# A change to a kernel

A Trainium2 kernel in raw Bass. Each change is traced through the code before it is run; then its result is given, and at the end why.

## The inputs

From the reference program:

~~~python
D_MODEL = 1024
BATCH = 1
SEQ = 512
DEPTH = 2
CHUNK = 64
Q_BLOCK = 128
HEAD_DIM = 64
N_HEADS_TOTAL = D_MODEL // HEAD_DIM
N_HEADS_B = N_HEADS_TOTAL // 4
N_HEADS_A = (N_HEADS_TOTAL - N_HEADS_B) // 2
N_HEADS_C = N_HEADS_TOTAL - N_HEADS_A - N_HEADS_B
DIFF_QK_DIM = HEAD_DIM // 2
DIFF_V_DIM = HEAD_DIM
WIDTH_A = N_HEADS_A * HEAD_DIM
WIDTH_B = N_HEADS_B * DIFF_V_DIM
WIDTH_C = N_HEADS_C * HEAD_DIM
B_QK_WIDTH = N_HEADS_B * 2 * DIFF_QK_DIM
D_MIX = WIDTH_A + WIDTH_B + WIDTH_C
IN_COLS = 3 * WIDTH_A + 2 * B_QK_WIDTH + WIDTH_B + 3 * WIDTH_C
LEFT_CHUNKS = 8
BAND = (LEFT_CHUNKS + 1) * CHUNK
REL_CLIP = 128
D_FF = 2816
NORM_EPS = 1e-6
NEG_INF = -1e30
FFN_RESIDUAL_WEIGHT = 0.5
N_META = 16
GROUP_HEAD_DIM = 64
D_MIX_2 = D_MODEL
ATTN_HEADS = 8
ATTN_HEAD_DIM = 64
D_ATTN = ATTN_HEADS * ATTN_HEAD_DIM
D_CONV = D_MIX_2 // 4
D_SC = D_MIX_2 - D_ATTN - D_CONV
CONV_KERNEL = 31
SC_KERNEL = 3
FFN_KERNEL = 3
RMS_EPS = 1e-6
LN_EPS = 1e-5
D_IN = sum(IN_SPLITS)
def setup_inputs(seed=0):
    out = dict(first_inputs(seed))
    for name, value in second_inputs(seed + 1).items():
        if name != "x":
            out[name + "_2"] = value
    return out
def setup_inputs(seed=0):
    import zlib
    import numpy as np
    out = dict(_drawn_inputs(seed))
    spreads = {}
    factors = {'diff_lambda_q1': 2.984,
     'diff_lambda_k1': 7.104,
     'a_dw_b_2': 4.28,
     'a_ln_g_2': 2.871,
     'a_ln_b_2': 8.0}
    for name, (base, spread) in spreads.items():
        noise = np.random.default_rng([zlib.crc32(name.encode()), seed]).standard_normal(out[name].shape)
        drawn = base * np.exp(spread * noise) if base else spread * noise
        out[name] = __import__('jax').numpy.asarray(drawn.astype(out[name].dtype))
    for name, factor in factors.items():
        out[name] = (out[name] * factor).astype(out[name].dtype)
    return out
~~~

## The kernel

This version passes the check below. Parts that the changes do not touch are left out, as marked.

~~~python
import math
from contextlib import ExitStack
import concourse.bass as bass
from concourse import mybir
F32 = mybir.dt.float32
F32R = mybir.dt.float32r
ALU = mybir.AluOpType
ACT = mybir.ActivationFunctionType
AX = mybir.AxisListType
P = 128
D = 1024
KD = D // P
FF = 2816
KF = FF // P
SEQ = 512
META = 16
LEAD = 4
LAYERS = 2
PAIR = 2 * P
# ... lines 20 to 31 left out
KINDS = "AAABBCCC"
# ... lines 33 to 40 left out
B_SCALE = 32.0 ** -0.5
# ... lines 42 to 60 left out
QB = 5
# ... lines 62 to 145 left out
LN_STEP = 13
# ... lines 147 to 196 left out
    return sum(k is not None for st in STEPS2[:step] for k in st.sums)
KIND = ["F1", "M1", "F1"] * LAYERS + ["M2", "F2"] * LAYERS
LAYER = [g // 3 for g in range(3 * LAYERS)] + [g // 2 for g in range(2 * LAYERS)]
NSTAGES = len(KIND)
LATE = [[2, 3] if k[0] == "M" else [3] for k in KIND]
OFF = [META if k[1] == "1" else 0 for k in KIND[:-1]] + [META - LEAD]
IN = [[(0, SEQ // 2), (SEQ // 2, SEQ // 2)] if k[1] == "1" else [(0, QTM), (QTM, QTM)] for k in KIND[:-1]]
OUT = IN[:-1] + [[(0, META + SEQ // 2), (META + SEQ // 2, SEQ // 2)]]
# ... lines 205 to 212 left out
OUTS = running([4 - len(m) + 2 * len(m) for m in LATE])
ADDS = running([{"F1": 6, "F2": 5, "M1": 7, "M2": 7}[k] for k in KIND])
# ... lines 215 to 217 left out
def post(g, h):
    return 4 * g + 2 + h + 1
class Chain:
    def __init__(self, eng, sem):
        self.eng, self.sem = eng, sem
# ... lines 223 to 229 left out
def program(nc, I, out):
    with ExitStack() as ctx:
        def sb(name, shape, dt=F32):
            return ctx.enter_context(nc.sbuf_tensor(name, shape, dt))
        def sem(name):
            return ctx.enter_context(nc.semaphore(name))
        TM = SEQ + META
        x = sb("x", [P, KD, TM])
        with nc.sbuf_tensor("thi", [P, 4, KD // 2, SEQ // 2], F32R) as thi:
# ... lines 239 to 243 left out
        with nc.sbuf_tensor("wsum", [P, 1024], F32) as wsum:
# ... lines 245 to 247 left out
        SS = sb("S", [P, 6, TM + META])
        S = [SS[:, i, :] for i in range(6)]
        r = sb("r", [P, TM])
        par = sb("par", [P, PAR_COLS])
        ident = sb("ident", [P, P])
        ones = sb("ones", [P, SEQ])
# ... lines 254 to 268 left out
        ps = ctx.enter_context(nc.psum_tensor("ps", [P, 8, 512], F32))
        xin = y[:, :, :].rearrange("p k t -> p (k t)")[:, 0:4 * D].rearrange("p (a d) -> p a d", a=4)
        sq = S[0:2]
        tt = S[2:4]
        acc = S[4]
        bc = S[5]
        area = ExitStack()
        xout = area.enter_context(nc.sbuf_tensor("xout", [P, 4, D], F32))
# ... lines 277 to 282 left out
        def ab(name, shape, dt=F32):
            return area.enter_context(nc.sbuf_tensor(name, shape, dt))
# ... lines 285 to 317 left out
        m2.vt16 = [ab(f"m2_vt16{i}", [P, 2 * META]) for i in range(2)]
        m2.v = [ab(f"m2_v{i}", [P, 4, P]) for i in range(2)]
        m2.v16 = [ab(f"m2_v16{i}", [2 * META, P]) for i in range(2)]
# ... lines 321 to 323 left out
        m2.pt16 = [ab(f"m2_pt16{i}", [2 * META, P]) for i in range(2)]
# ... lines 325 to 365 left out
        metain = ab("metain", [META, D])
# ... lines 367 to 397 left out
        def edge_semaphores():
            s = Record()
            s.part_done = sem("part_done")
            s.out_free = sem("out_free")
            s.norm_sums = sem("norm_sums")
            s.norm_log = sem("norm_log")
            s.norm_made = sem("norm_made")
            s.x_new = sem("x_new")
            s.x_hi = sem("x_hi")
            s.x_lo = sem("x_lo")
            s.x_squared = sem("x_squared")
            s.x_summed = sem("x_summed")
# ... lines 410 to 415 stand in the diff
            s.o_lo_out = sem(f"{b}_o_lo_out")
            s.slopes = sem(f"{b}_slopes")
            s.b_act_steps = sem(f"{b}_b_act_steps")
            s.b_summed = sem(f"{b}_b_summed")
            s.b_logged = sem(f"{b}_b_logged")
# ... lines 421 to 474 left out
        s_ot, s_oh, s_oc, s_out = sem("s_ot"), sem("s_oh"), sem("s_oc"), sem("s_out")
        CR = 2
        b1 = Stack(
            n=1, s=first_semaphores("b1",
                                    semaphores("b1")), T=SEQ, off=META, nh=1, TW=P, NT=4, GL=2 * FFN_GRAN + MIX1_GRAN,
# ... lines 480 to 483 left out
        last = Stack(
            n=2, s=b2.s, T=LEAD + SEQ, off=META - LEAD, nh=2, TW=b2.TW, NT=b2.NT, GL=b2.GL, evf_layer=b2.evf_layer,
# ... lines 486 to 496 left out
        def load_raw(sp, b, g, slot, src, shape):
# ... lines 498 to 500 left out
            sp.dma_start(dst, src.rearrange("(k p) c -> p k c", p=P)).then_inc(b.s.weights_landed[slot], 16)
        def split_hi(act, b, g, g2, slot, n=1024, into=None):
# ... lines 503 to 506 left out
            act.activation(into[:, 0:n], raw[slot][:, 0:n], ACT.Copy).then_inc(b.s.weights_hi, 1)
# ... lines 508 to 516 left out
        def tile_mm(pe, b, bank, slot, wcol, hi, lo, first, last):
            wh, wl = (whi[slot], wlo[slot]) if isinstance(slot, int) else slot
            wh, wl = wh[:, wcol:wcol + P], wl[:, wcol:wcol + P]
            for n, (t0, w) in enumerate(halves(b)):
                o = ps[:, bank + n, 0:w]
                pe.matmul(o, wh, hi[:, t0:t0 + w], start=first, stop=False)
# ... lines 523 to 525 left out
        def home(g, m, q):
# ... lines 527 to 530 left out
            if m not in LATE[g] or (KIND[g][0] == "F" and q < 2):
# ... lines 532 to 542 left out
        def sum_bank(g, what):
            if what == "post 0":
                return 0
            n = {"post 1": 0, "pre 0": 1, "pre 1": 2}[what]
            return {"F1": (1, 3, 1), "M1": (6, 4, 6), "M2": (1,), "F2": (1,), None: (4,)}[
                KIND[g] if g < NSTAGES else None][n]
# ... lines 549 to 551 left out
        def ycols(g, h):
            t0, w = OUT[g][h]
# ... lines 554 to 557 left out
        def part_mm(pe, o, wh, wl, hi, lo, first, last):
            pe.matmul(o, wh, hi, start=first, stop=False)
            pe.matmul(o, wh, lo, start=False, stop=False)
            return pe.matmul(o, wl, hi, start=False, stop=last)
        def pe_post_sum(pe, g, h):
            t0, w = OUT[g][h]
# ... lines 564 to 571 stand in the diff
            if g > 0:
                pe.wait_ge(e.norm_log, post(g - 1, 1))
            if KIND[g][1] == "1":
                pe.matmul(ps[:, sum_bank(g, f"pre {h}"), 0:w], ones[:, 0:P], y[:, 0, c0:c0 + w],
                          start=True, stop=True).then_inc(e.norm_sums, 1)
                return
            for i in range(2):
                ins = pe.matmul(spare(g, h)[:, i, :], ones[:, 0:P], y[:, 0, c0 + i * (w // 2):c0 + (i + 1) * (w // 2)],
                                start=True, stop=True)
            ins.then_inc(e.norm_sums, 1)
        def pe_first(pe, b, g, gb, tiles):
# ... lines 583 to 592 left out
            for h, (t0, w) in enumerate(IN[g]):
                pe.wait_ge(e.out_free, max(OUTS[g] - 1 + h, 0))
# ... lines 595 to 612 left out
                if h == 0:
# ... lines 614 to 616 left out
                    if g == 0:
                        pe.wait_ge(e.x_new, 7)
# ... lines 619 to 625 left out
        def act_norm(act, idx, bank, dst, bias=None):
            act.wait_ge(e.norm_sums, idx)
            src, log = (ps[:, bank, 0:dst.shape[1]], dst) if isinstance(bank, int) else (
                bank, dst.rearrange("p (a t) -> p a t", a=2))
            act.activation(log, src, ACT.Ln, bias=eps[:, :] if bias is None else bias,
                           scale=1.0 / D).then_inc(e.norm_log, 1)
            act.wait_ge(e.norm_log, idx)
            act.activation(dst, dst, ACT.Exp, scale=-0.5).then_inc(e.norm_made, 1)
        def act_post_norm(act, g, h):
            t0, w = OUT[g][h]
            act_norm(act, post(g, h), sum_bank(g, "post 0") if h == 0 else sum_bank(g + 1, "post 1"),
                     bc[:, t0:t0 + w], 0.0 if KIND[g] == "F1" else None)
        def act_pre_norm(act, g, h):
            t0, w = IN[g][h]
            act_norm(act, pre(g, h), sum_bank(g, f"pre {h}") if KIND[g][1] == "1" else spare(g, h), r[:, t0:t0 + w])
            if KIND[g] == "F1":
                act.activation(ye[:, t0:t0 + w], ps[:, sum_bank(g, f"pre {h}"), 0:w], ACT.Copy,
                               bias=EPS * EPS * D / P, scale=EPS / P).then_inc(e.eps_made, 1)
        def act_x_hi(act, g, col, h, p):
            t0, w = IN[g][h]
            c0, _ = xcols(g, h)
            act.wait_ge(e.x_new, 8 * g + 4 * h + p + 1)
            for c in (2 * p, 2 * p + 1):
                ins = act.activation(xhi[:, c, t0:t0 + w], x[:, c, c0:c0 + w], ACT.Copy, scale=gain(col, LAYER[g], c))
            ins.then_inc(e.x_hi, 1)
        def act_x_square(act, g, h, p):
            c0, w = xcols(g, h)
            act.activation(y[:, 2 * p:2 * p + 2, c0:c0 + w], x[:, 2 * p:2 * p + 2, c0:c0 + w],
                           ACT.Square).then_inc(e.x_squared, 1)
        def dve_x_lo(dve, g, col, h, p):
            t0, w = IN[g][h]
            c0, _ = xcols(g, h)
            dve.wait_ge(e.x_hi, 8 * g + 4 * h + p + 1)
            for c in (2 * p, 2 * p + 1):
                ins = dve.scalar_tensor_tensor(out=xlo[:, c, t0:t0 + w], in0=x[:, c, c0:c0 + w],
# ... lines 661 to 664 left out
        def dve_x_sum(dve, g, h, ch):
            c0, w = xcols(g, h)
            dve.wait_ge(e.x_squared, 8 * g + 4 * h + 4)
            for n in (4, 2):
                a = y[:, 0:n, c0:c0 + w]
                ch(dve.tensor_tensor(a, a, y[:, n:2 * n, c0:c0 + w], ALU.add))
                ch.wait()
            dve.tensor_tensor(y[:, 0, c0:c0 + w], y[:, 0, c0:c0 + w], y[:, 1, c0:c0 + w],
                              ALU.add).then_inc(e.x_summed, 1)
        def pool_y(pool, b, g):
            def add(dst, src):
                pool.tensor_tensor(dst, dst, src, ALU.add).then_inc(e.y_summed, 1)
            n, done = 1, ADDS[g]
            for m in range(LATE[g][0]):
                for o in range(2):
                    if m + o == 0:
                        continue
                    pool.wait_ge(e.y_squared, 8 * g + 2 * m + o + 1)
                    pool.wait_ge(e.y_summed, done)
                    add(acc[:, 0:b.T], sq[o][:, 0:b.T])
                    done += 1
            if KIND[g] == "F1":
                pool.wait_ge(e.eps_made, 2 * KIND[:g + 1].count("F1"))
                pool.wait_ge(e.y_summed, done)
                add(acc[:, 0:b.T], ye[:, 0:b.T])
            if KIND[g][0] == "M":
                for h in range(2):
                    t0, w = OUT[g][h]
                    pool.wait_ge(e.y_squared, 8 * g + 5 + 2 * h)
                    for o in range(2):
                        pool.wait_ge(e.y_summed, done)
                        add(acc[:, t0:t0 + w], sq[o][:, t0:t0 + w])
                        done += 1
        def act_yevac(act, b, g, m, post_col):
            for o in range(2):
                c = 2 * m + o
                if c > 2:
                    act.wait_ge(e.y_summed, ADDS[g] + c - 2)
                dst = acc if c == 0 else sq[c % 2]
                act.activation(tview(b, dst[:, 0:b.T]), pview(b, obank(g, m, o)),
                               ACT.Square).then_inc(e.y_squared, 1)
            for o in range(2):
                c = 2 * m + o
                ins = act.activation(tview(b, y[:, c, OFF[g]:OFF[g] + b.T]), pview(b, obank(g, m, o)), ACT.Copy,
                                     scale=gain(post_col, LAYER[g], c))
            ins.then_inc(e.out_free, 1)
        def act_ypart(act, b, g, gb, nq, m, h, post_col):
            t0, w = OUT[g][h]
            y0, _ = ycols(g, h)
            if h == 0:
                act.wait_ge(e.part_done, PARTS[g] + LATE[g].index(m) + 1)
            else:
                act.wait_ge(b.s.granules_done, gb + nq * (m + 1) + CR)
            if KIND[g][0] == "F":
                act.wait_ge(e.y_summed, ADDS[g] + 5)
            else:
                act.wait_ge(e.y_summed, ADDS[g] + 3 + (2 * h + 2 if m == 3 else 0))
# ... lines 722 to 743 stand in the diff
                dve.wait_ge(e.norm_made, post(g, h))
                dve.wait_ge(e.out_free, OUTS[g + 1] - (1 - h) * len(LATE[g]))
                def t2(p):
                    return tt[p % 2][:, 0:2 * w].rearrange("p (a t) -> p a t", a=2)
                def scaled(p):
# ... lines 749 to 754 stand in the diff
                    ch.wait()
                    dve.tensor_tensor(x2, x2, t2(p), ALU.add).then_inc(e.x_new, 1)
                    if p < 3:
                        scaled(p + 1)
                    if h == 0 and p == 1 and third is not None:
# ... lines 760 to 767 stand in the diff
                dve_x_sum(dve, g + 1, 0, ch)
                next_lo(dve, g + 1, 3)
                dve_x_sum(dve, g + 1, 1, ch)
                next_lo(dve, g + 1, 4)
        def sp_first(sp, b, f, up_rows):
# ... lines 773 to 785 left out
        def sp_ffn(sp, b, l, f, first=False):
            def up_rows(i, q):
                W = f.gate if q < 2 else f.up
                return W[bass.ds(l * D + (q % 2) * 512, 512), bass.ds(i * PAIR + f.upoff * (q // 2), PAIR)]
            if first:
# ... lines 791 to 795 left out
            with sp.Fori(2 if first else 0, UP_ITERS) as i:
                for q in range(4):
                    load_raw(sp, b, f.gb(l) + 4 * i + q, q % 2, up_rows(i, q), (4, PAIR))
            for m in range(DOWN_PAIRS):
                for q, k in enumerate(DOWN_Q):
                    src = f.down[bass.ds(l * FF + q * 512, k * P), m * PAIR:(m + 1) * PAIR]
                    load_raw(sp, b, f.gb(l) + UP_GRAN + 6 * m + q, q % 2, src, (k, PAIR))
        def pe_up_granule(pe, b, l, f, i, q, between=None):
            g = f.gb(l) + 4 * i + q
            pe.wait_ge(b.s.weights_split, g + 1 + CR)
            first = q % 2 == 0
            if first:
                pe.wait_ge(b.s.hidden_free, f.ev(l) + 2 * i + q // 2 + 1)
            apart = isinstance(i, int) and i == 0 and not b.conv
            for o in range(2):
                if o == 1 and between is not None:
                    between()
                for kk in range(4):
# ... lines 814 to 821 left out
                    ins = tile_mm(pe, b, bank, q % 2, wcol,
                                  xhi[:, k, :], xlo[:, k, :], first and kk == 0, not first and kk == 3)
            ins.then_inc(b.s.granules_done, 1)
        def pe_strassen(pe, b, l, f, i, q, count):
# ... lines 826 to 843 left out
            for a in range(2):
                kp = 2 * (q % 2) + a
                for bank, h, first, last, wt, mv in (
# ... lines 847 to 853 left out
                    ins = part_mm(pe, ps[:, b0 + bank, h * hw:h * hw + hw], *wt, *mv,
                                  s2 == 0 and a == 0 and first, s2 == 1 and a == 1 and last)
            ins.then_inc(b.s.granules_done, 1)
        def pe_out(pe, b, g, gb, qs, hi, lo, ready=None, second=None, begun=0):
            nq = len(qs)
            for m in range(begun, LATE[g][0]):
                if m == 1 and second is not None:
                    second()
                if m == 2:
                    pe.wait_ge(e.out_free, OUTS[g] + 1)
# ... lines 864 to 874 left out
        def pe_late(pe, b, g, gb, qs, hi, lo):
            nq = len(qs)
            whole = 2 if KIND[g][0] == "F" else 0
            def tile(h, m, q, k, o):
                t0, w = OUT[g][h]
# ... lines 880 to 884 left out
            for q in range(whole):
                m = LATE[g][0]
                if q == 0:
                    pe.wait_ge(e.out_free, OUTS[g] + m - 1)
# ... lines 889 to 894 left out
            for h in range(2):
                n = 0
                for m in LATE[g]:
                    if h == 0 and not whole:
                        pe.wait_ge(e.out_free, OUTS[g] + m - 1)
# ... lines 900 to 934 left out
        def act_ffn(act, b, g, f):
# ... lines 936 to 945 left out
            def sums_hi(count, q):
                act.wait_ge(b.s.sums_made, STRASSEN_GRAN * n + count)
                act.activation(sumhi[q % 2][:, :], wsum[:, :], ACT.Copy).then_inc(b.s.sums_hi, 1)
# ... lines 949 to 952 left out
            def blocks_hi(i, q, count):
                act.wait_ge(b.s.weights_landed[q % 2], 16 * (f.gb2(l) + 2 * i + q // 2) + 16)
                act.wait_ge(b.s.granules_done, gb + 4 * i + q + 1)
                act.activation(blocks(whi[q % 2]), blocks(raw[q % 2]), ACT.Copy).then_inc(b.s.weights_hi, 1)
                sums_hi(count, q)
            def corner(i):
                act.wait_ge(b.s.granules_done, gb + 4 * i + 4 + CR)
                act.wait_ge(b.s.hidden_free, f.ev(l) + 2 * i + 1 + CR)
                act.activation(S[0][:, SEQ // 2:SEQ], ps[:, 4, 0:SEQ // 2], ACT.Copy).then_inc(b.s.corner_out, 1)
# ... lines 962 to 966 left out
            def t_hi(*cs):
                for c in cs:
                    j = T_ORDER[c]
                    act.wait_ge(b.s.t_made, 4 * n + c + 1)
                    act.activation(thi[:, j, :, :], tsum[:, j, :, :], ACT.Copy).then_inc(b.s.t_hi, 1)
# ... lines 972 to 977 left out
            def hidden(i):
# ... lines 979 to 981 left out
                for o in range(2):
                    act.wait_ge(b.s.hidden_done, f.hb(l) + 2 * i + o + 1)
                    act.activation(hhi[:, bass.ds(2 * i + o, 1), 0:b.T].rearrange("p a t -> p (a t)"),
                                   S[4 + o][:, 0:b.T], ACT.Copy).then_inc(b.s.hidden_hi, 1)
# ... lines 986 to 1004 left out
            else:
# ... lines 1006 to 1036 left out
                if g == 0:
                    act.wait_ge(s_revd, 16)
                    b0 = rev_dram[0:1, P - 1:P]
                    src = bass.AP(tensor=b0.tensor, offset=b0.offset, ap=[[640, 12], [-1, P], [1, SEQ]])
                    act.dma_start(tbias_dram, src).then_inc(s_tbias, 16)
# ... lines 1042 to 1057 left out
        def act_out(act, b, g, gb, gb2, qs, first=2):
# ... lines 1059 to 1341 left out
        def dve_out(dve, b, g, gb, qs, ch, first=2):
# ... lines 1343 to 1349 left out
            factor = 0.5 if KIND[g] == "F1" else 1.0
# ... lines 1351 to 1357 left out
        def act_first(act):
# ... lines 1359 to 1368 left out
            act.activation(whi[2][:, :], raw2[:, :], ACT.Copy).then_inc(b1.s.weights_hi, 1)
# ... lines 1370 to 1390 left out
        def sp_mix1(sp, l):
            b = b1
            for p in range(8):
                for j in range(3):
                    g = 3 * p + j
                    src = win1[bass.ds(l * D, D), QKV1[p][j]:QKV1[p][j] + P]
                    load_raw(sp, b, mgb(l) + g, g % 2, src, (8, P))
                if p == 1:
                    sp.wait_ge(e.norm_sums, pre(3 * l + 1, 1))
# ... lines 1400 to 1405 left out
        def sp_wout(sp, b, l, gb, W):
            for m in range(DOWN_PAIRS):
                for q in range(2):
                    src = W[bass.ds(l * D + q * 512, 512), m * PAIR:(m + 1) * PAIR]
# ... lines 1410 to 1423 left out
        def pe_mix1(pe, l):
# ... lines 1425 to 1478 left out
            def vtrans(p):
# ... lines 1480 to 1482 left out
                for t in range(4):
                    ins = pe.transpose(ps[:, 2, P * t:P * t + P], m1.vt[p % 2][:, P * t:P * t + P], ident[:, :])
                ins.then_inc(s.transposed, 1)
            def ptrans(u, h):
# ... lines 1487 to 1493 left out
                for t in range(j + 1):
                    c0 = tcol(u, h) + P * t
                    ins = pe.transpose(ps[:, tbank(u, h), c0:c0 + P], m1.w[u % 3][:, h, P * t:P * t + P],
                                       ident[:, :])
# ... lines 1498 to 1512 left out
            def norm_sums(c):
# ... lines 1514 to 1520 left out
            for st in STEPS1:
# ... lines 1522 to 1536 left out
                if st.norm:
                    norm_sums(0)
                    norm_sums(1)
# ... lines 1540 to 1554 left out
        def act_mix1(act, l):
# ... lines 1556 to 1565 left out
            def outputs(p_):
                act.wait_ge(s.pv_done, U + 4 * p_ + 4)
                if KINDS[p_] == "B":
                    act.activation(m1.ob[:, p_ - 3, :], ps[:, 3, :], ACT.Copy).then_inc(s.o_hi_out, 1)
# ... lines 1570 to 1572 left out
                else:
                    act.activation(m1.ohi[:, p_, :], ps[:, 3, :], ACT.Copy).then_inc(s.o_hi_out, 1)
            def transposed(v, h):
# ... lines 1576 to 1579 left out
                act.activation(m1.pt[v % 2][:, h, :, :].rearrange("p a b -> p (a b)")[:, 0:nn],
                               ps[:, tbank(v, h), tcol(v, h):tcol(v, h) + nn], ACT.Copy).then_inc(s.transposed_out, 1)
# ... lines 1582 to 1603 left out
            def values(p):
                act.wait_ge(s.transposed, TE + TEV1["v", p] + 1)
                act.activation(m1.v[p % 2][:, :, :].rearrange("p a b -> p (a b)"), ps[:, 2, :],
                               ACT.Copy).then_inc(s.transposed_out, 1)
# ... lines 1608 to 1617 left out
            for h in range(4):
                ins = act.activation(m1.slope[:, h, :], ident[:, :], ACT.Copy, scale=-SLOPE[h])
            ins.then_inc(s.slopes, 1)
            for n_step, st in enumerate(STEPS1):
# ... lines 1622 to 1648 left out
                        hi_split(g + 2)
                if st.norm:
                    for c in range(2):
                        act.wait_ge(s.b_summed, l * 2 + c + 1)
                        act.activation(m1.rb[:, c, :], ps[:, 6 + c, :], ACT.Ln, bias=eps[:, :],
# ... lines 1654 to 1659 stand in the diff
                        ins = act.activation(m1.ohi[:, 3 + c, :], m1.ob[:, c, :], ACT.Copy,
                                             scale=par[:, bass.ds(l + PAR_SUBLN, 1)])
                    ins.then_inc(s.b_hi, 1)
            act_out(act, b, sub, mgb(l) + 24, mgb2(l) + 12, OUT_Q)
        def dve_mix1(dve, l, ch):
# ... lines 1665 to 1668 left out
            def evac(g):
# ... lines 1670 to 1672 left out
                factor = (B_SCALE if KINDS[p] == "B" else 0.125) if j == 0 else 1.0
                dve.scalar_tensor_tensor(out=dst[:, :], in0=ps[:, gbank1(g), :], scalar=factor, in1=r[:, 0:SEQ],
# ... lines 1675 to 1691 left out
            def probabilities(u):
# ... lines 1693 to 1709 left out
                else:
                    d = w[:, 2:4, n - P:n]
                    ch(dve.tensor_tensor(d, d, later[:, :].unsqueeze(1).to_broadcast([P, 2, P]), ALU.max))
                    ch.wait()
                    for h in range(2):
                        ch(dve.tensor_tensor_scan(m1.scan[:, h, SEQ - n:SEQ][:, ::-1], w[:, 2 + h, 0:n][:, ::-1],
                                                  ones[:, 0:n], 1.0, ALU.mult, ALU.mult))
# ... lines 1717 to 1720 left out
                    dve.tensor_tensor(d, d, strict[:, :].unsqueeze(1).to_broadcast([P, 2, P]),
# ... lines 1722 to 1798 left out
        def sp_mix2(sp, l):
            for g in range(OUT2):
# ... lines 1801 to 1803 left out
                c0 = COLS2[col2(g)]
                row = l * D if c0 else l * KD * P
                load_raw(sp, b2, g2b(l) + g, g % 2, win2[bass.ds(row, D), c0:c0 + P], (8, P))
            for m in range(DOWN_PAIRS):
                for j, q in enumerate(OUT2_ORDER):
                    src = wout2[bass.ds(l * D + q * 512, 512), m * PAIR:(m + 1) * PAIR]
                    load_raw(sp, b2, g2b(l) + OUT2 + 2 * m + j, j, src, (4, PAIR))
# ... lines 1811 to 1814 left out
        def unit2(u):
            p, qb = divmod(u, QB)
            return p, qb, (0 if qb == 0 else META + P * (qb - 1)), (META if qb == 0 else P), META + P * qb
# ... lines 1818 to 1826 left out
        def pe_mix2(pe, l):
# ... lines 1828 to 1920 left out
            def ptrans(u, h, n_step):
# ... lines 1922 to 1925 left out
                if h == 0:
                    bank, c0 = tail_bank(qb)
# ... lines 1928 to 1934 left out
            def pv(u):
# ... lines 1936 to 1941 left out
                c0 = P * max(qb - 1, 0)
# ... lines 1943 to 1949 left out
            def sums(k, n_step):
# ... lines 1951 to 1964 left out
                for bank, (t0, w) in zip((SUMS_BANK, SUMS_BANK + 1), halves(b)):
                    for j, src in enumerate(srcs):
                        ins = pe.matmul(ps[:, bank, 0:w], mat[:, 0:P], src[:, t0:t0 + w],
# ... lines 1968 to 2019 left out
        def act_mix2(act, l):
# ... lines 2021 to 2031 left out
            act.preload_act_table_set("natural_log_exp_and_others")
# ... lines 2033 to 2038 left out
            for g in range(2, 8):
                if g > 2:
                    hi_split(g + 2)
                if g == 3:
                    act.wait_ge(s.forget_sums, l + 1)
                    for a in (0, 64):
                        ins = act.activation(m2.nfx[a:a + 8, :], m2.nf, ACT.Copy)
                    ins.then_inc(s.forget_hi, 1)
                if g == 4:
                    act.wait_ge(s.a_gate_in, l + 1)
                    act.activation(aconv[:, :, :], aconv[:, :, :], ACT.Sigmoid).then_inc(s.a_gate_done, 1)
                    act.preload_act_table_set("natural_log_exp_and_others")
            def transposed(v, h):
# ... lines 2052 to 2055 left out
                if h == 0:
                    src = ps[0:2 * META, 6, 0:P] if qb == QB - 1 else ps[0:2 * META, 2, 3 * P:4 * P]
                    ins = act.activation(m2.pt16[v % 2][:, :], src, ACT.Copy)
                if qb:
                    ins = act.activation(m2.pt[v % 2][:, h, 0:qb, :].rearrange("p a b -> p (a b)"),
                                         ps[:, 2, 0:P * qb], ACT.Copy)
                ins.then_inc(s.transposed_out, 1)
            def norm(u):
                n = unit2(u)[4]
                act.wait_ge(s.inv_done, U + u + 1)
                for h in range(2):
                    w = m2.w[u % 3][:, h, 0:n]
                    ins = act.activation(w, w, ACT.Copy, scale=m2.inv[u % 3][:, h:h + 1])
# ... lines 2069 to 2080 left out
            def outputs(v):
                p, qb, t0, nq, n = unit2(v)
                if qb in (0, QB - 1):
                    act.wait_ge(s.pv_done, U + v + 1)
                    dst, src = (y[:, p, 0:META], ps[:, 3, 0:META]) if qb == 0 else (y[:, p, META:TM], ps[:, 3, :])
                    act.activation(dst, src, ACT.Copy).then_inc(s.o_hi_out, 1)
            def square(c):
                t = head_tile(c)
                if c == 3:
                    act.wait_ge(s.head_scaled, l * 8 + 2)
                    act.wait_ge(s.pv_done, U + UNITS2)
                    act.activation(t[:, META:TM], ps[:, 3, :], ACT.Square)
                    act.wait_ge(s.o_hi_out, l * 8 + 2 * c + 2)
                    act.activation(t[:, 0:META], y[:, c, 0:META], ACT.Square).then_inc(s.head_squared, 1)
# ... lines 2095 to 2114 left out
            def hi(c):
                act.wait_ge(s.head_scaled, l * 8 + HEADS_ORDER.index(c) + 1)
                act.activation(m2.ohi[:, c, :], y[:, c, :], ACT.Copy,
                               scale=gain(PAR_HEADG, l, c)).then_inc(s.head_hi, 1)
            def pw_out(o):
                act.wait_ge(s.granules_done if o else s.pw_done, g2b(l) + PW2 + 1 + CR if o else l + 1)
                act.activation(tview(b, y[:, 4 + o, :]), pview(b, 0), ACT.Copy).then_inc(s.pw_out, 1)
            for n_step, st in enumerate(STEPS2):
# ... lines 2123 to 2130 left out
                if st.pw:
                    inverse(st.sums[0])
                if st.sc is not None:
                    exps(st.sc)
                if n_step != UNITS2 and not st.pw:
# ... lines 2136 to 2141 stand in the diff
                    for j in OUT_STEP[n_step]:
                        out_hi(act, b, sub, g2b(l) + OUT2, g2b2(l) + OUT2 // 2, OUT_Q, j)
                inverse(st.sums[1])
                if st.pw:
                    pw_out(1)
                inverse(st.sums[2])
                if st.vt is not None:
                    act.wait_ge(s.transposed, TE + TEV2["v", st.vt] + 1)
                    act.activation(m2.v16[st.vt % 2][:, :], ps[0:2 * META, 7, 0:P], ACT.Copy)
                    act.activation(m2.v[st.vt % 2][:, :, :].rearrange("p a b -> p (a b)"), ps[:, 2, :],
                                   ACT.Copy).then_inc(s.transposed_out, 1)
# ... lines 2153 to 2160 left out
                if n_step == LN_STEP + 1:
                    act.wait_ge(s.ln_centered, l + 1)
                    act.activation(m2.lsq[:, :, :], aconv[:, :, :], ACT.Square).then_inc(s.ln_squared, 1)
                if n_step == LN_STEP + 3:
# ... lines 2165 to 2171 left out
                    act.activation(m2.ahi[:, :, :], aconv[:, :, :], ACT.Copy).then_inc(s.ln_silu, 1)
                    act.preload_act_table_set("natural_log_exp_and_others")
# ... lines 2174 to 2179 left out
        def dve_mix2(dve, l, ch):
# ... lines 2181 to 2195 left out
            def values_of_meta(g, bank):
                p = max(i for i in range(4) if g >= QKV2[i])
                if g - QKV2[p] == 2:
                    for h in range(2):
                        a = 64 * h
                        ch(dve.tensor_tensor(m2.vt16[p % 2][a:a + 64, h:2 * META:2],
                                             ps[a:a + 64, bank, 0:META], r[a:a + 64, 0:META], ALU.mult))
            def evac(g):
                dve.wait_ge(s.granules_done, g2b(l) + g + 1 + CR)
                rows = 8 if g == 0 else P
                src = ps[0:rows, gbank(g):gbank(g) + 2, 0:b.w]
# ... lines 2207 to 2210 left out
                if g in QKV2:
                    ins = dve.scalar_tensor_tensor(out=dst, in0=src, scalar=0.125, in1=rr, op0=ALU.mult, op1=ALU.mult)
                else:
                    ins = dve.tensor_tensor(dst, src, rr, ALU.mult)
# ... lines 2215 to 2248 left out
            def depthwise(n):
                for t, c in DW_OPS[dw_at[0]:dw_at[0] + n]:
                    w = par[:, bass.ds(l * 2 * TAPS + (PAR_DW + 2 * t + c), 1)]
                    src, dst = apad[:, c, t:t + TM], aconv[:, c, :]
                    if t == 0:
                        dve.tensor_scalar(dst, src, w, par[:, bass.ds(l * 2 + (PAR_DWB + c), 1)], ALU.mult,
                                          ALU.add).then_inc(s.dw_taps, 1)
                    else:
                        dve.wait_ge(s.dw_taps, l * len(DW_OPS) + 2 * (t - 1) + c + 1)
                        dve.scalar_tensor_tensor(out=dst, in0=src, scalar=w, in1=dst, op0=ALU.mult,
# ... lines 2259 to 2277 left out
            for a, n in ((0, SEQ), (SEQ, META)):
                ch(dve.tensor_tensor_scan(m2.nf[:, a:a + n], ones[0:8, 0:n], m2.lf[:, a:a + n],
# ... lines 2280 to 2386 left out
        PSIZE = [96, 106, 124, 88, 88, 88]
        PCOL = [0, 96, 202, 326, 414, 502]
# ... lines 2389 to 2423 left out
        def pool_masks(pool):
            pool.memset(ident[:, :], 0.0).then_inc(s_mask, 1)
            pool.wait_ge(s_mask, 1)
            pool.affine_select(out=ident[:, :], in_=ident[:, :], compare_op=ALU.not_equal, fill=1.0, base=0,
# ... lines 2428 to 2441 left out
        def dve_setup(dve, ch):
            dve.memset(ones[:, :], 1.0).then_inc(s_ones, 1)
# ... lines 2444 to 2452 left out
            def copies(h, ps_):
                for p in ps_:
                    dve.wait_ge(s_xt, 4 * h + p + 1)
                    c0, w = xcols(0, h)
                    dve.tensor_copy(x[:, 2 * p:2 * p + 2, c0:c0 + w],
                                    ps[:, 4 * h + p, :].rearrange("p (c t) -> p c t", c=2)).then_inc(e.x_new, 1)
# ... lines 2459 to 2472 left out
            ch(dve.tensor_copy(x[:, :, 0:META], ps[:, 1, 0:KD * META].rearrange("p (k t) -> p k t", k=KD)))
# ... lines 2474 to 2481 left out
            dve.tensor_scalar(rev[:, 0:640 - 257], ones[0:12, 0:640 - 257], relin[:, 256:257], None,
# ... lines 2483 to 2503 left out
        def act_setup(act):
# ... lines 2505 to 2510 left out
            act.preload_act_table_set("natural_log_exp_and_others")
            act.wait_ge(s_ones, 3)
        def act_constants(act):
            act.wait_ge(s_const, 1)
            act.activation(identr[:, :], ident[:, :], ACT.Copy).then_inc(s_round, 1)
            for i in range(4):
                a = 32 * i
                act.activation(sel[a:a + 32, :], ident[a:a + 32, a:a + 8], ACT.Copy).then_inc(s_round, 1)
# ... lines 2519 to 2521 left out
            act.activation(negr[:, :], negc[:, :], ACT.Copy).then_inc(s_round, 1)
            act.activation(distr[:, :], dist[:, :], ACT.Copy).then_inc(s_round, 1)
        def pe_setup(pe):
# ... lines 2525 to 2527 left out
            for h, ld in enumerate((s_ld[1], s_ld[6])):
                if h == 1:
                    pe.wait_ge(s_ld[0], 16 * 6)
                    pe.transpose(ps[:, 7, 0:PSIZE[0]], prow[0][0:PSIZE[0], :],
                                 ident[0:PSIZE[0], 0:PSIZE[0]]).then_inc(s_pt, 1)
                pe.wait_ge(ld, 16)
                for c in range(KD):
                    if h == 1 and c == 6:
                        pe.wait_ge(s_pc, 1)
                    for a in range(2):
                        t0 = P * (2 * (c % 2) + a)
                        ins = pe.transpose(ps[:, 4 * h + c // 2, t0:t0 + P], xin[:, 2 * h + a, P * c:P * c + P],
                                           ident[:, :])
                    if c % 2:
                        ins.then_inc(s_xt, 1)
        def pe_params(pe):
            pe.wait_ge(s_ld[2], 16 * NLD_PAR)
            pe.wait_ge(e.x_new, 2)
            for c in range(KD):
                ins = pe.transpose(ps[:, 1, META * c:META * c + META], metain[:, P * c:P * c + P],
                                   ident[0:META, 0:META])
            ins.then_inc(s_xt, 1)
            pe.wait_ge(e.x_new, 4)
            for i in range(1, 6):
                n_ = PSIZE[i]
                c0 = PCOL[i] - PSIZE[0]
                pe.transpose(ps[:, 3, c0:c0 + n_], prow[i][0:n_, :], ident[0:n_, 0:n_]).then_inc(s_pt, 1)
# ... lines 2555 to 2560 left out
        def _(sp):
            for l in range(LAYERS):
                sp_ffn(sp, b1, l, f1, first=(l == 0))
# ... lines 2564 to 2566 left out
                sp_mix2(sp, l)
                sp_ffn(sp, b2, l, fg)
            for a in range(2):
                sp.wait_ge(s_oh, 2 * a + 2)
                sp.dma_start(out[0, P * a:P * a + P, :], xout[:, a, :]).then_inc(s_out, 16)
# ... lines 2572 to 2579 stand in the diff
            pool_setup(pool)
            for l in range(LAYERS):
                pool_y(pool, b1, l * 3)
                pool_mix1(pool, l)
                pool_y(pool, b1, l * 3 + 1)
# ... lines 2585 to 2590 left out
        def _(act):
            act_setup(act)
            act_first(act)
            for l in range(LAYERS):
                act_ffn(act, b1, 3 * l, f1)
                act_mix1(act, l)
                act_ffn(act, b1, 3 * l + 2, f2)
# ... lines 2598 to 2607 stand in the diff
            dve_setup(dve, ch)
            for l in range(LAYERS):
                dve_ffn(dve, b1, 3 * l, f1, ch)
                dve_mix1(dve, l, ch)
                dve_ffn(dve, b1, 3 * l + 2, f2, ch)
# ... lines 2613 to 2621 stand in the diff
            for l in range(LAYERS):
                pe_ffn(pe, b1, 3 * l, f1)
                pe_mix1(pe, l)
                pe_ffn(pe, b1, 3 * l + 2, f2)
            for l in range(LAYERS):
                pe_mix2(pe, l)
# ... lines 2628 to 2642 stand in the diff
        "mix_pre_g_2", "mix_post_g_2", "w_in_2", "b_forget_2", "a_dw_w_2", "a_dw_b_2", "a_ln_g_2", "a_ln_b_2",
        "a_pw_w_2", "sc_conv_w_2", "head_g_2", "w_out_2", "ffn_pre_g_2", "ffn_post_g_2", "ffn_w_up_2",
        "ffn_conv_w_2", "ffn_w_down_2"]
def kernel(**inputs):
    import numpy as np
# ... lines 2648 to 2660 left out
~~~

## The check

Each version is built for the chip and then run in the instruction-level simulator with its race detector on. The run must end, and the outputs must be finite and agree with the reference within bounds. A version can fail by a data race, a semaphore race, a deadlock, NaN or inf, wrong values, a read of memory that it has not written, or a refusal by the build. The simulator fills memory that was never written with NaN and refuses most reads of bytes that still belong to an earlier tile. The race detector takes semaphore waits and drains, with what follows from them, as order. Queue order serves between TensorE's matmuls and transposes, except in the row-tile case below; on another engine it does not order a compute instruction's write after an earlier compute instruction's read, whatever the distance. It also counts as data races, when nothing orders them, two engines on one PSUM bank and 32-partition quadrant, reads included; two matmuls from different row tiles of one tiling mode into one bank and quadrant; and two Pool instructions in which different Q7 cores both read or both write the same 16 partitions, the cores being counted from each operand's start partition. A wait on an engine's compute instruction covers its earlier compute instructions. Most reads of SBUF or PSUM bytes last written under another tensor's name are refused, padding included.

## Change 1, to the kernel above

~~~diff
--- before.py
+++ after.py
@@ -410,6 +410,7 @@
             s.y_squared = sem("y_squared")
             s.y_summed = sem("y_summed")
             s.y_added = sem("y_added")
+            s.y_first = sem("y_first")
             s.eps_made = sem("eps_made")
             return s
         def first_semaphores(b, s):
@@ -564,8 +565,15 @@
             o = ps[:, sum_bank(g, "post 0") if h == 0 else sum_bank(g + 1, "post 1"), 0:w]
             if h == 0:
                 pe.wait_ge(e.out_free, OUTS[g] + 3)
-            pe.wait_ge(e.y_added, 4 * g + 2 * h + 2)
-            pe.matmul(o, ones[:, 0:P], acc[:, t0:t0 + w], start=True, stop=True).then_inc(e.norm_sums, 1)
+                pe.wait_ge(e.y_added, 2 * g + 2)
+                pe.matmul(o, ones[:, 0:P], acc[:, t0:t0 + w], start=True, stop=True).then_inc(e.norm_sums, 1)
+                return
+            pe.wait_ge(e.y_summed, ADDS[g + 1])
+            pe.matmul(o, ones[:, 0:P], acc[:, t0:t0 + w], start=True, stop=False)
+            pe.wait_ge(e.y_first, g + 1)
+            pe.matmul(o, ones[:, 0:P], sq[0][:, t0:t0 + w], start=False, stop=False)
+            pe.wait_ge(e.y_squared, 8 * (g + 1))
+            pe.matmul(o, ones[:, 0:P], sq[1][:, t0:t0 + w], start=False, stop=True).then_inc(e.norm_sums, 1)
         def pe_pre_sum(pe, g, h):
             c0, w = xcols(g, h)
             pe.wait_ge(e.x_summed, 2 * g + h + 1)
@@ -722,22 +730,24 @@
             b0, step = obank(g, m, 0) + h, obank(g, m, 1) - obank(g, m, 0)
             for o in range(2):
                 ins = act.activation(sq[o][:, t0:t0 + w], ps[:, b0 + o * step, 0:w], ACT.Square)
+                if o == 0 and h == 1 and m == 3:
+                    ins.then_inc(e.y_first, 1)
             ins.then_inc(e.y_squared, 1)
             for o in range(2):
                 c = 2 * m + o
                 ins = act.activation(y[:, c, y0:y0 + w], ps[:, b0 + o * step, 0:w], ACT.Copy,
                                      scale=gain(post_col, LAYER[g], c))
             ins.then_inc(e.out_free, 1)
-        def dve_y_add(dve, g, h):
-            t0, w = OUT[g][h]
-            dve.wait_ge(e.y_summed, ADDS[g + 1] - (2 if h == 0 and KIND[g][0] == "M" else 0))
-            dve.wait_ge(e.y_squared, 8 * (g + 1) - (1 - h) * len(LATE[g]))
+        def dve_y_add(dve, g):
+            t0, w = OUT[g][0]
+            dve.wait_ge(e.y_summed, ADDS[g + 1] - (2 if KIND[g][0] == "M" else 0))
+            dve.wait_ge(e.y_squared, 8 * (g + 1) - len(LATE[g]))
             a = acc[:, t0:t0 + w]
             for o in range(2):
-                dve.wait_ge(e.y_added, 4 * g + 2 * h + o)
+                dve.wait_ge(e.y_added, 2 * g + o)
                 dve.tensor_tensor(a, a, sq[o][:, t0:t0 + w], ALU.add).then_inc(e.y_added, 1)
         def dve_edge(dve, g, ch, factor, nxt, third=None):
-            dve_y_add(dve, g, 0)
+            dve_y_add(dve, g)
             for h in range(2):
                 t0, w = OUT[g][h]
                 c0, _ = ycols(g, h)
@@ -749,6 +759,13 @@
                     ch(dve.scalar_tensor_tensor(out=t2(p), in0=y[:, 2 * p:2 * p + 2, c0:c0 + w], scalar=factor,
                                                 in1=bc[:, t0:t0 + w].unsqueeze(1).to_broadcast([P, 2, w]),
                                                 op0=ALU.mult, op1=ALU.mult))
+                if h == 1 and g + 1 == NSTAGES:
+                    for p in range(4):
+                        y2 = y[:, 2 * p:2 * p + 2, c0:c0 + w]
+                        dve.scalar_tensor_tensor(out=y2, in0=y2, scalar=factor,
+                                                 in1=bc[:, t0:t0 + w].unsqueeze(1).to_broadcast([P, 2, w]),
+                                                 op0=ALU.mult, op1=ALU.mult).then_inc(e.x_new, 1)
+                    return
                 scaled(0)
                 for p in range(4):
                     x2 = x[:, 2 * p:2 * p + 2, c0:c0 + w]
@@ -760,8 +777,6 @@
                         third()
                     if nxt is not None and p > 0:
                         dve_x_lo(dve, g + 1, nxt, h, p - 1)
-                if h == 0:
-                    dve_y_add(dve, g, 1)
                 if nxt is not None:
                     dve_x_lo(dve, g + 1, nxt, h, 3)
             if nxt is not None:
@@ -1654,6 +1669,7 @@
                                        scale=1.0 / 64).then_inc(s.b_logged, 1)
                     act.wait_ge(s.b_logged, l * 2 + 2)
                     act.activation(m1.rb[:, :, :], m1.rb[:, :, :], ACT.Exp, scale=-0.5).then_inc(s.b_act_steps, 1)
+                    act.preload_act_table_set("sigmoid_and_others")
                 if n_step == B_NORM + 2:
                     act.wait_ge(s.b_scaled, l + 1)
                     for c in range(2):
@@ -2136,6 +2152,8 @@
                     inverse(st.sums[0])
                 if st.tr is not None and unit2(st.tr)[1] > 0:
                     transposed(st.tr, 1)
+                if n_step == LN_STEP + 3:
+                    act.preload_act_table_set("silu_and_others")
                 if n_step in OUT_STEP:
                     for c in HI_STEP[n_step]:
                         hi(c)
@@ -2572,8 +2590,10 @@
             for a in range(2, 4):
                 sp.wait_ge(s_oh, a + 3)
                 sp.dma_start(out[0, P * a:P * a + P, 0:512], xout[:, a, 0:512]).then_inc(s_out, 16)
-                sp.wait_ge(s_oc, a - 1)
-                sp.dma_start(out[0, P * a:P * a + P, 512:1024], xout[:, a, 512:1024]).then_inc(s_out, 16)
+            sp.wait_ge(s_oc, 1)
+            sp.dma_start(out[0, 2 * P:3 * P, 512:1024], xout[:, 2, 512:1024]).then_inc(s_out, 16)
+            sp.wait_ge(s_oh, 7)
+            sp.dma_start(out[0, 3 * P:4 * P, 512:1024], xout[:, 3, 512:1024]).then_inc(s_out, 16)
             sp.wait_ge(s_out, 96)
         @block.gpsimd
         def _(pool):
@@ -2598,10 +2618,9 @@
             for l in range(LAYERS):
                 act_mix2(act, l)
                 act_ffn(act, stack2(l), 3 * LAYERS + 2 * l + 1, fg)
-            for a in range(4):
-                for h in range(2 if a < 2 else 1):
-                    act.wait_ge(s_ot, 2 * a + h + 1)
-                    act.activation(xout[:, a, 512 * h:512 * h + 512], ps[:, 2 * a + h, :], ACT.Copy).then_inc(s_oh, 1)
+            for a, h, made in ((0, 0, 1), (0, 1, 2), (1, 0, 3), (1, 1, 4), (2, 0, 5), (3, 0, 6), (3, 1, 8)):
+                act.wait_ge(s_ot, made)
+                act.activation(xout[:, a, 512 * h:512 * h + 512], ps[:, 2 * a + h, :], ACT.Copy).then_inc(s_oh, 1)
         @block.vector
         def _(dve):
             ch = Chain(dve, b1.s.dve_steps)
@@ -2613,9 +2632,8 @@
             for l in range(LAYERS):
                 dve_mix2(dve, l, ch)
                 dve_ffn(dve, stack2(l), 3 * LAYERS + 2 * l + 1, fg, ch)
-            for a in range(2, 4):
-                dve.wait_ge(s_ot, 2 * a + 2)
-                dve.tensor_copy(xout[:, a, 512:1024], ps[:, 2 * a + 1, :]).then_inc(s_oc, 1)
+            dve.wait_ge(s_ot, 7)
+            dve.tensor_copy(xout[:, 2, 512:1024], ps[:, 5, :]).then_inc(s_oc, 1)
         @block.tensor
         def _(pe):
             pe_setup(pe)
@@ -2628,15 +2646,28 @@
                 pe_ffn(pe, stack2(l), 3 * LAYERS + 2 * l + 1, fg)
             pe.wait_ge(e.out_free, OUTS[NSTAGES] - 1)
             pe_post_sum(pe, NSTAGES - 1, 1)
-            for a in range(4):
+            for a in range(2):
                 for h in range(2):
                     for c in range(4):
-                        pe.wait_ge(e.x_new, 8 * NSTAGES + 4 * (a // 2) + 2 * h + c // 2 + 1)
-                        if a == 2 and c == 0:
-                            pe.wait_ge(e.out_free, OUTS[NSTAGES])
+                        pe.wait_ge(e.x_new, 8 * NSTAGES + 2 * h + c // 2 + 1)
                         t0 = META + P * a
                         ins = pe.transpose(ps[:, 2 * a + h, P * c:P * c + P], x[:, 4 * h + c, t0:t0 + P], ident[:, :])
                     ins.then_inc(s_ot, 1)
+            pe.wait_ge(e.out_free, OUTS[NSTAGES])
+            def added(p, src, first):
+                h, c = p // 2, p % 2 * 2
+                for a in (2, 3):
+                    t0 = META + P * a
+                    for i in range(2):
+                        o = ps[:, 2 * a + h, P * (c + i):P * (c + i) + P]
+                        ins = pe.matmul(o, src[:, 2 * p + i, t0:t0 + P], ident[:, :], start=first, stop=not first)
+                    if p % 2 and not first:
+                        ins.then_inc(s_ot, 1)
+            for p in range(4):
+                added(p, x, True)
+            for p in range(4):
+                pe.wait_ge(e.x_new, 8 * NSTAGES + 4 + p + 1)
+                added(p, y, False)
 _INS = ["x", "ffn1_pre_g", "ffn1_w_gate", "ffn1_w_up", "ffn1_w_down", "ffn1_post_g", "mix_pre_g", "w_in", "rel_bias",
         "diff_lambda_q1", "diff_lambda_k1", "diff_lambda_q2", "diff_lambda_k2", "diff_subln_g", "w_out",
         "mix_post_g", "ffn2_pre_g", "ffn2_w_gate", "ffn2_w_up", "ffn2_w_down", "ffn2_post_g", "meta_tokens_2",
~~~

### Trace

1. The diff in order.
- New semaphore `y_first`.
- `pe_post_sum`: h=0 waits `y_added` 2g+2. h=1 sums `acc`, `sq[0]` and `sq[1]` by three accumulating matmuls into the "post 1" bank, behind `y_summed`, `y_first` and `y_squared`.
- `act_ypart`: the `sq[0]` Square with h=1, m=3 increments `y_first`.
- `dve_y_add`: only the h=0 half remains; its `y_added` base becomes 2g.
- `dve_edge`: at the last stage, h=1, it scales `y` in place with four `x_new` increments and returns. The h=1 call of `dve_y_add` goes.
- Two `preload_act_table_set` calls, in `act_mix1` and `act_mix2`.
- Output DMAs: the order and the waits on `s_oh`/`s_oc` change.
- ACT evacuation: seven copies. DVE evacuation: one copy, bank 5.
- PE tail: rows a=0,1 still transpose `x` into banks 0-3. Rows a=2,3 become matmuls against `ident`, `x` first and `y` after, into banks 4-7.

2. `y_added`. Per stage two increments remain, from `dve.wait_ge(e.y_added, 2 * g + o)`. For g=0 the waits are 0 and 1 and PE waits 2; for g=9 they are 18 and 19 and PE waits 20. The counts agree.

3. `y_squared` and `y_first`. In an F stage `LATE` is [3]: `act_yevac` gives 2 for each of m=0,1,2, and `act_ypart` gives one per half, 8 in all. In an M stage it is 4+2+2=8. The h=0 wait `8 * (g + 1) - len(LATE[g])` is 8g+7 for F and 8g+6 for M, where both h=0 parts are done. `y_first` rises once per stage, so g+1 is right.

4. Can the accumulating post sum read `acc` too early? `y_summed` at `ADDS[g + 1]` covers all Pool adds: 6 for F1 (five plus `ye`), 5 for F2, 7 for M. For M, `sq[0]` at m=3, h=1 is written only after `ADDS[g] + 7`, so the Pool reads of m=2 are past. The three matmuls use one bank and one column range with `start=True` only on the first, and no other matmul stands between them. The sum is right.

5. Can the first of those matmuls collide with ACT, as it no longer waits for the last Square? In the earlier code the wait covered Square, but the two `ACT.Copy` reads of the same banks come after the Square increments and were not covered by `y_added`. So that wait never covered ACT's last Copy reads. `obank` is left out, so its exact banks cannot be listed. No fault is shown here.

6. Can the next stage overwrite `acc`, `sq[0]` or `sq[1]` while PE reads them? ACT passes `act.wait_ge(e.norm_sums, idx)` for post(g,1) in `act_post_norm`, and the increment sits on the third matmul. DVE passes `norm_made` for post(g,1) at h=1. Pool's next adds wait for the next stage's Squares. Closed for the printed writers.

7. Last stage on DVE. For h=1, DVE waits `norm_made` post(9,1) and `out_free` `OUTS[10]`, then scales `y` in place. PE waits `8 * NSTAGES + 4 + p + 1`, that is 85 to 88, one per pair. The setup gives 8 and the stages 8 each, so 80+4 stands after h=0 and 85 is p=0 of h=1. The counts fit. `y` and `x` are SBUF operands and `ident` is [P, P], legal for matmul.

8. Output semaphores. `s_ot`: a=0 gives 1,2; a=1 gives 3,4; p=1 of `y` gives 5 (a=2) and 6 (a=3); p=3 gives 7 and 8. ACT waits 1,2,3,4,5,6,8 and DVE 7: each matches its bank 0,1,2,3,4,6,7 or 5. SP waits `s_oh` 2,4,5,6, then `s_oc` 1, then `s_oh` 7. Six DMAs give 96. No hang.

9. Table preloads. Their names are strings to a builder call, and the Trainium skill does not list a silu set. Nothing printed shows a refusal.

10. PE tail, bank ownership. At the end PE runs `pe_post_sum(pe, NSTAGES - 1, 1)`, whose bank is `sum_bank(NSTAGES, "post 1")`. The key is None, the tuple is `(4,)` and n=0, so it is bank 4. ACT's `act_post_norm(g=9, h=1)` then reads that bank: `act.activation(log, src, ACT.Ln, ...)` with src `ps[:, 4, 0:256]`.

The new writes start with `added(0, x, True)`: h=0, a=2, `ps[:, 2 * a + h, ...]` = bank 4, columns 0-127. Is ACT's Ln ordered before them?

11. The waits PE passes between the post sum and that write are `x_new` 81 to 84, then `out_free` `OUTS[NSTAGES]`. The values 81-84 come from DVE's h=0 pass, which waits `norm_made` post(9,0) and `out_free` one short of the last. Nothing there depends on norm_made post(9,1).

The last `out_free` increment is on `act_ypart`'s Copy for h=1. This comes before the Ln on ACT's queue, because the Ln waits for a `norm_sums` that needs that part's Squares. It therefore covers nothing later.

The removed loop waited `x_new` `8 * NSTAGES + 4 * (a // 2) + ...`, which for a=2 was 85. That came from DVE's h=1 pass, behind `norm_made` post(9,1), and so behind the Ln. The new code places this wait only before the `y` matmuls. The waits on `norm_log` stand in `pe_pre_sum`, which does not run here. So PE's write of bank 4 and ACT's read of it, all quadrants, same bytes, have no order. The PSUM page of the Trainium skill says a TensorE write and a ScalarE access of one bank and quadrant must be kept apart by semaphore.

12. A second matter in the same bank: four column blocks are each begun with `start=True` before any `y` block is added. For bank 4 the order is columns 0, 128, 256, 384. The Trainium skill's PSUM page says each such start clears the written bits of the whole 2 KiB bank on those quadrants. After the fourth, only columns 384-511 are set. The `y` matmul with `start=False` on columns 0-127 then overwrites instead of adding. Three of four blocks per bank would hold scaled `y` without the residual `x`, in rows 256-511. These values are finite and wrong.

13. Ranking. The unordered access on bank 4 is met first, at the first `x` matmul into it, and exists on every schedule as a missing order. The lost residual shows only when outputs are compared. The forecast is a data race between PE's `added(0, x, True)` and ACT's Ln of the last post norm, with wrong values behind it.

Verdict before the run: it fails with a data race (chance of passing: 4 in 100).

### Result

The version failed with a data race.

~~~text
PsumBankConflict: PSUM bank conflict (core 0): Activation READ(ps) and the earlier PE WRITE(ps) both use PSUM bank 4, partitions 0-31, and nothing orders them: the earlier instruction is PE instruction #21616 and engine Activation is only synchronized with PE instructions through #21598.
Prior Instruction I-25746 :  PE Matmult out=[dt.float32@ps_set+2176:[[4096, 128], [1, 128]]] in=[dt.float32@ident_set:[[128, 128], [1, 128]], dt.float32@x_set+800:[[4224, 128], [1, 128]]] start_tensor_calc=True stop_tensor_calc=False tile_size=(128, 128) tile_position=(0, 0) 
Current Instruction I-5511 : ACT Activation wait:S[norm_sums]>=40 out=[dt.float32@S_set+2980:[[3264, 128], [1, 256]]] in=[dt.float32@ps_set+2048:[[4096, 128], [1, 256]], dt.float32@eps_set:[[1, 128], [1, 1]], 0.0009765625, 0] func=ActivationFunctionType.Ln  update:S[norm_log]++1
~~~

## Trying a fix

Steps 10 and 11 found it: PE #21616 is the second `x` matmul of `added(0, x, True)`, bank 4 from column 128, unordered with ACT's Ln behind `norm_sums` 40. PE must await `norm_log` 40. Step 12's repeated `start=True` needs one start per bank.

~~~diff
--- before.py
+++ after.py
@@ -2655,4 +2655,5 @@
                     ins.then_inc(s_ot, 1)
             pe.wait_ge(e.out_free, OUTS[NSTAGES])
+            pe.wait_ge(e.norm_log, post(NSTAGES - 1, 1))
             def added(p, src, first):
                 h, c = p // 2, p % 2 * 2
@@ -2661,5 +2662,6 @@
                     for i in range(2):
                         o = ps[:, 2 * a + h, P * (c + i):P * (c + i) + P]
-                        ins = pe.matmul(o, src[:, 2 * p + i, t0:t0 + P], ident[:, :], start=first, stop=not first)
+                        ins = pe.matmul(o, src[:, 2 * p + i, t0:t0 + P], ident[:, :],
+                                        start=first and c + i == 0, stop=not first)
                     if p % 2 and not first:
                         ins.then_inc(s_ot, 1)
~~~

The `norm_log` count 40 rises when the Ln completes, and PE has already issued the sum it needs, so no cycle arises. Each of banks 4 to 7 is started once, at column 0; the other `x` blocks meet clear bits and overwrite, and `y` then adds. Remaining risks are an earlier reader of banks 5 to 7 in left-out lines and a fault in the output copies, whose counts agree on paper. Chance of passing: 86 in 100.

The patched version stopped with an error in the simulator.

~~~text
RuntimeError: I-25764: start=False matmul into ps outside an open accumulation group in that PSUM bank (none started, already stopped, or the data belongs to another group): missing start=True?
~~~

### A second try, on top of the first

The run shows that the first fault is gone and the first patch fell short: it left one start per bank but not one stop. The x matmuls with `start=False` passed. Counting one number each for the added `norm_log` wait and the `x_new` wait, from I-25746 in the first message, I-25764 is likely the second `y` matmul into bank 4. The one before it, at column 0, carries `stop=not first`, that is `stop=True`, and closes the bank's group, so this `start=False` matmul has no open group. Each bank has one start at `c + i == 0`, so it needs one stop, on its last `y` matmul, where `c + i == 3`. That matmul also carries the `s_ot` increment, so no evacuation reads an open group. Restoring a start per block would lose `x` again, as step 12 shows.

~~~diff
--- before.py
+++ after.py
@@ -2663,5 +2663,5 @@
                         o = ps[:, 2 * a + h, P * (c + i):P * (c + i) + P]
                         ins = pe.matmul(o, src[:, 2 * p + i, t0:t0 + P], ident[:, :],
-                                        start=first and c + i == 0, stop=not first)
+                                        start=first and c + i == 0, stop=not first and c + i == 3)
                     if p % 2 and not first:
                         ins.then_inc(s_ot, 1)
~~~

Every bank of 4 to 7 now holds one group of eight matmuls: start at column 0 of `x`, stop at the last column block of `y`, which is also where `s_ot` rises. No `start=False` matmul stands outside it. Four groups are open together, but in four banks. What remains is an unseen reader of banks 5 to 7 or a fault in the output copies that the earlier stops hid. Chance of passing: 90 in 100.

The patched version passed the check.

The pass confirms that the `norm_log` wait orders the Ln before the `x` matmuls, and that one start and one stop per bank are accepted; it was not run on a chip. The patch cures the race. It also holds the `x` matmuls in banks 5 to 7 behind the Ln, which reads only bank 4. No run tested the single start alone, so the lost residual stays unproven by a run.

## Why change 1 failed

Two engines' accesses to one PSUM bank and quadrant must be ordered, reads against reads included: that is the check's rule and the PSUM page's. Before the change the `x_new` wait at a=2, for 85, did this, because DVE raised that count behind `norm_made` of the same norm. A chip would be harmed where the two overlap, by `PSUM_COLLISION` and wrong data, and also where the `x` matmuls write bank 4 first, since the Ln then reads `x` there in place of the sum.

The second fault has two halves. A start clears the written bits of the whole bank on the quadrants it writes, so blocks there that are all begun before any is added to may share only one start, the bank's first. The simulator's message adds that a `start=False` matmul needs an open group in its bank, so here `stop=True` belongs on the bank's last matmul alone. The PSUM page gives the stop flag no observable effect on hardware, so the stop half answers the simulator's rule; the start half concerns the sums on the chip.

The trace in hindsight. Steps 10 and 11 decided the case and hold: bank 4 from `(4,)`, and no wait between the post sum and `added(0, x, True)` that follows the Ln. The first message confirms both.

Step 12 saw the repeated starts but not the early stops. With `stop=not first`, the first `y` matmul in a bank already ended its group, and the run of the first try stopped on this. Step 13 is therefore wrong that the second fault shows only when outputs are compared: in this simulator the run would most likely have ended with an error before any comparison. The patched version has one start, at `c + i == 0`, and one stop, at `c + i == 3`.

Step 5 rested on the left-out `obank`, and step 9 on the builder's unseen handling of table names. The patched version keeps both places unchanged and passed, which settles those doubts for this check.

To carry over. When a loop that writes PSUM is split so that some writes go ahead of a semaphore wait, list what that wait also ordered, here another engine's last read of the bank. When several column blocks share a bank and its quadrants, and all are begun before later matmuls add to them, give `start=True` only to the first matmul there, and, for this simulator, `stop=True` only to the last.
